# A change to a kernel

A Trainium2 kernel in raw Bass. Each change is traced through the code before it is run; then its result is given, and at the end why.

## The inputs

From the reference program:

~~~python
D_MODEL = 1024
BATCH = 1
SEQ = 256
DEPTH = 2
HEAD_DIM = 64
N_Q_HEADS = 8
N_KV_HEADS = 2
GQA_GROUP = N_Q_HEADS // N_KV_HEADS
WINDOW = 128
ROPE_THETA = 10000.0
RET_HEADS = 4
RET_QK_DIM = 128
RET_V_DIM = 2 * RET_QK_DIM
RET_CHUNK = 128
RET_THETA = 10000.0
D_FF = 4 * D_MODEL
EPS = 1e-6
ATT_Q = N_Q_HEADS * HEAD_DIM
ATT_KV = N_KV_HEADS * HEAD_DIM
RET_QK = RET_HEADS * RET_QK_DIM
RET_V = RET_HEADS * RET_V_DIM
SPLIT_SIZES = (ATT_Q, ATT_KV, ATT_KV, RET_QK, RET_QK, RET_V, RET_V, D_MODEL, D_MODEL)
W_IN = sum(SPLIT_SIZES)
SPLIT_POINTS = tuple(int(v) for v in np.cumsum(SPLIT_SIZES)[:-1])
ATT_WIDTH = D_MODEL // 2
HEAD_DIM_2 = 128
ATT_HEADS = ATT_WIDTH // HEAD_DIM_2
ROT_DIM = HEAD_DIM_2 // 4
ROPE_THETA_2 = 500000.0
MOBA_BLOCK = 256
MOBA_TOPK = 3
Q_CHUNK = 128
POOL_WIDTH = D_MODEL // 2
POOL_WINDOWS = (2, 4, 8, 16)
POOL_GROUPS = len(POOL_WINDOWS)
POOL_GROUP_W = POOL_WIDTH // POOL_GROUPS
EVEN_IN = 4 * ATT_WIDTH + 2 * POOL_WIDTH
S5_STATE = 64
def setup_inputs(seed=0):
    out = dict(first_inputs(seed))
    for name, value in second_inputs(seed + 1).items():
        if name != "x":
            out[name + "_2"] = value
    return out
def setup_inputs(seed=0):
    import zlib
    import numpy as np
    out = dict(_drawn_inputs(seed))
    spreads = {}
    factors = {'o_lam_re_2': 8.0,
     'o_b_re_2': 2.979,
     'o_b_im_2': 3.315,
     'o_c_re_2': 2.919,
     'o_c_im_2': 3.127,
     'o_glu_b_2': 8.0,
     'o_ln_b_2': 8.0}
    for name, (base, spread) in spreads.items():
        noise = np.random.default_rng([zlib.crc32(name.encode()), seed]).standard_normal(out[name].shape)
        drawn = base * np.exp(spread * noise) if base else spread * noise
        out[name] = jnp.asarray(drawn.astype(out[name].dtype))
    for name, factor in factors.items():
        out[name] = (out[name] * factor).astype(out[name].dtype)
    return out
~~~

## The kernel

This version passes the check below. Parts that the changes do not touch are left out, as marked.

~~~python
from contextlib import ExitStack
import concourse.bass as bass
import numpy as np
from concourse import mybir
F32 = mybir.dt.float32
F32R = mybir.dt.float32r
ALU = mybir.AluOpType
ACT = mybir.ActivationFunctionType
AX_X = mybir.AxisListType.X
P = 128
D = 1024
SEQ = 256
DEPTH = 2
T = SEQ // P
KD = D // P
COLS = 512
KP = 4
EPS = 1e-6
FF = 4 * D
F_GROUPS = FF // COLS
# ... lines 21 to 30 left out
POOL_PAD = 16
# ... lines 32 to 35 left out
HALF = 4
# ... lines 37 to 65 left out
E_OUT_PIECE = E_PIECE + 12
O_PIECE = E_OUT_PIECE + 4
GLU_PIECE = O_PIECE + 10
PW_PIECE = GLU_PIECE + 2
O_OUT_PIECE = PW_PIECE + 1
ALL_PIECES = O_OUT_PIECE + 4
E_USE = DEPTH * USES
E_OUT_USE = E_USE + 6
O_USE = E_OUT_USE + 2
GLU_USE = O_USE + 5
PW_USE = GLU_USE + 2
O_OUT_USE = PW_USE + 1
# ... lines 78 to 83 stand in the diff
RAW_SWITCH = O_PIECE + RAW_RING
RAW_ODD = (0, 1, 4, 0, 1, 4, 0, 1, 0, 2, 3, 1, 0)
RAW_SLOTS = [p % RAW_RING for p in range(RAW_SWITCH)] + list(RAW_ODD)
RAW_KEPT = 2
WARM, WARM_WAIT = 9, 2
SPLIT_RING = 3
AHEAD = 2
V_MIX, V_MLP, V_LRE, V_LIM, V_PSC, V_D, V_GLUB, V_LNG, V_LNB, V_ROWS = (
    0, 16, 32, 48, 64, 68, 72, 80, 84, 88)
KEPT_TABLES = ("ident", "minus_half", "odd_group_row", "odd_group_state", "stacked_eye")
LATE_TABLES = ("causal", "att2_cos", "att2_sin", "pool_first")
def shape_constants():
# ... lines 96 to 98 left out
    tabs = {"ident": np.eye(P, dtype=f), "minus_half": np.full((P, 4), -0.5)}
# ... lines 100 to 114 left out
    before = np.where(part[None, :] > part[:, None], 0.0, NEG)
# ... lines 116 to 128 left out
    order = list(KEPT_TABLES) + [n for n in tabs if n not in KEPT_TABLES + LATE_TABLES] + list(LATE_TABLES)
# ... lines 130 to 133 left out
def build_program(nc, ins, consts, where, out):
    ctx = ExitStack()
    with ctx:
        def sb(name, shape, dt=F32):
            return ctx.enter_context(nc.sbuf_tensor(name, shape, dt))
        def sem(name):
            return ctx.enter_context(nc.semaphore(name))
# ... lines 141 to 144 left out
        ident = tab("ident")
        FIRST_TABLES = where[KEPT_TABLES[-1]][1]
        raw = sb("raw", [P, RAW_KEPT, KP, COLS])
        w_hi = sb("w_hi", [P, SPLIT_RING, KP, COLS], F32R)
        w_lo = sb("w_lo", [P, SPLIT_RING, KP, COLS], F32R)
        x = sb("x_sb", [P, T, D])
        h = sb("h_sb", [P, T, D])
# ... lines 152 to 154 left out
        uT_hi = sb("uT_hi", [P, KD, SEQ], F32R)
        uT_lo = sb("uT_lo", [P, KD, SEQ], F32R)
# ... lines 157 to 180 left out
        ssq = sb("ssq", [P, NORMS, T, 2])
        mean = sb("mean", [P, NORMS, T])
        rstd = sb("rstd", [P, NORMS, T])
# ... lines 184 to 194 left out
        inv_den = sb("inv_den", [P, 2, T])
        top2 = sb("top2", [P, ATT2_HEADS, T])
        neg_top2 = sb("neg_top2", [P, ATT2_HEADS, T])
        den2 = sb("den2", [P, ATT2_HEADS, T])
        inv_den2 = sb("inv_den2", [P, ATT2_HEADS, T])
        s5_small = sb("s5_small", [P, 16, S5_TILES])
        ln_stat = sb("ln_stat", [P, T, 6])
        ln_mv = sb("ln_mv", [P, T, 2])
# ... lines 203 to 208 stand in the diff
            return max(i for i in range(p) if RAW_SLOTS[i] == RAW_SLOTS[p])
        def raw_at(p):
            slot = RAW_SLOTS[p]
            if slot < RAW_KEPT:
                return raw[:, slot, :, :]
            at = RAW_THIRD if slot == RAW_RING else ARENA + (slot - RAW_KEPT) * KP * COLS
            return arena[:, at:at + KP * COLS].rearrange("p (k n) -> p k n", k=KP)
        def area(start, *shape):
# ... lines 217 to 226 left out
        z_rv = area(3584, T, D)
        z_rg = area(5632, T, D)
        z_ga = area(7680, T, D)
        z_gb = area(9728, T, D)
# ... lines 231 to 245 left out
        g_final = area(12288, D)
        PW = POOL_PAD + SEQ
        xg = area(8192, T, D)
# ... lines 249 to 257 left out
        sq_junk = area(12288, 2 * T, 512)
# ... lines 259 to 269 left out
        g_post = [area(10240, D), area(0, D)]
        g_pre = [area(13312, D), area(11264, D)]
# ... lines 272 to 287 left out
        bank = ctx.enter_context(nc.psum_tensor("bank", [P, 8, 512], F32))
        OUT = [bank[:, 0, :], bank[:, 1, :]]
# ... lines 290 to 322 left out
        out0_done = sem("out0_done")
        out_free = [sem(f"out_free{i}") for i in range(2)]
# ... lines 325 to 327 left out
        sq_done = [sem(f"sq_done{t}") for t in range(T)]
        mean_ready = sem("mean_ready")
        rstd_ready = sem("rstd_ready")
# ... lines 331 to 421 left out
        ln_scale = sem("ln_scale")
        ln_done = sem("ln_done")
        ln_turned = sem("ln_turned")
        conv_silu = sem("conv_silu")
        drive_done = sem("drive_done")
        drive_read = sem("drive_read")
        scans_done = sem("scans_done")
        states_ready = sem("states_ready")
# ... lines 430 to 435 stand in the diff
        dve_order = sem("dve_order")
        pool_order = sem("pool_order")
        class Order:
            def __init__(self, eng, s):
                self.eng, self.sem, self.n = eng, s, 0
            def mark(self, ins):
                self.n += 1
                ins.then_inc(self.sem, 1)
            def settle(self):
                self.eng.wait_ge(self.sem, self.n)
            def link(self, ins):
                self.mark(ins)
                self.settle()
        def w_in_piece(l, g, half):
            n = AKV_WIDTH if g == AKV else COLS
            w = ins["w_in"][l].rearrange("(k p) n -> p k n", p=P)
            return w[:, half * KP:half * KP + KP, W_IN_START[g]:W_IN_START[g] + n]
        def square_piece(w, c, half):
            return w.rearrange("(k p) n -> p k n", p=P)[:, half * KP:half * KP + KP, c * COLS:(c + 1) * COLS]
        def last_piece(n):
# ... lines 456 to 464 left out
            if n < GLU_USE:
                return E_PIECE + 2 * (n - E_USE) + 1
            if n < O_OUT_USE:
                return GLU_PIECE + n - GLU_USE
            return O_OUT_PIECE + 2 * (n - O_OUT_USE) + 1
        def stat_count(n, t):
            if n in (2 * DEPTH + 2, 2 * DEPTH + 3):
                return T * (2 * DEPTH + 1) + 2 * t + n - 2 * DEPTH - 1
            return T * (n if n <= 2 * DEPTH else n - 1) + t + 1
        def tile_turns(m, t, i):
            return 4 * 4 * DEPTH + 2 * T * m + 2 * t + i + 1
        def piece_split(eng, p):
            if p in POOL_PIECES:
                eng.wait_ge(lo_pool_ready, POOL_PIECES.index(p) + 1)
            else:
                eng.wait_ge(lo_ready, p + 1 - sum(i < p for i in POOL_PIECES))
        def whole(eng, n, t):
            if t == 0:
                eng.wait_ge(out0_done, n + 1)
            else:
                eng.wait_ge(piece_used, last_piece(n) + 1)
        def rotate_pairs(eng, o, l, t, tmp, between=lambda part: None):
            for g in (RQ, RK):
                eng.wait_ge(out_free[t], l * USES + g + 1)
# ... lines 489 to 504 left out
            eng.tensor_tensor(zp[:, :, :, 1], ap[:, :, :, 1], bp[:, :, :, 1], ALU.add).then_inc(rot_done[t], 1)
            eng.wait_ge(rot_done[t], l + 1)
        def rotate_halves(eng, o, l, t, tmp):
            for g in (AQ, AKV):
                eng.wait_ge(out_free[t], l * USES + g + 1)
# ... lines 510 to 523 left out
            for e, op in ((0, ALU.subtract), (1, ALU.add)):
# ... lines 525 to 533 left out
        def _(sp):
            def rows_of_x(half, landed):
                to = slice(half * COLS, (half + 1) * COLS)
                for t in range(T):
                    sp.dma_start(x[:, t, to], ins["x"][0, t * P:(t + 1) * P, to]).then_inc(landed[t], 16)
# ... lines 539 to 576 left out
            for l in range(DEPTH):
# ... lines 578 to 586 left out
                for f in range(-2, F_GROUPS):
                    if l == DEPTH - 1 and f == 0:
                        for t in range(T):
                            sp.wait_ge(out_free[t], l * USES + USE_UP)
# ... lines 591 to 613 left out
            sp.dma_start(g_post[0], ins["post_norm_g_2"][0].partition_broadcast(P)).then_inc(gpost_landed[0], 16)
# ... lines 615 to 629 left out
            for c in range(2):
                for half in range(2):
                    load(square_piece(ins["o_w_out_2"][0], c, half))
                if c == 0:
                    sp.wait_ge(states_ready, HALF)
                    sp.dma_start(g_post[1], ins["post_norm_g_2"][1].partition_broadcast(P)).then_inc(gpost_landed[1], 16)
            assert n[0] == ALL_PIECES
            for half in range(2):
                to = slice(half * COLS, (half + 1) * COLS)
                sp.wait_ge(x_final, half + 1)
                sp.dma_start(out[0, 0:P, to], x[:, 0, to]).then_inc(stored, 16)
            for i, to in enumerate(LAST_COLUMNS):
                sp.wait_ge(x_final, 2 + i + 1)
                sp.dma_start(out[0, P:2 * P, to], x[:, 1, to]).then_inc(stored, 16)
            sp.wait_ge(stored, 16 * 5)
        @block.tensor
        def _(pe):
            def piece_ready(p):
                piece_split(pe, p)
            def out_ready(n, t):
                if n > 0:
                    pe.wait_ge(out_free[t], n)
# ... lines 652 to 694 left out
            def tokens_out(n, p0, pieces, in_hi, in_lo, width=COLS, turn=None, halves=(0, 1), rows_ready=None,
                           banks=OUT, banks_free=None, amid=None):
                for i in range(pieces):
                    p = p0 + i
                    if turn is None:
                        pe.wait_ge(hi_ready, p + 1)
                    else:
                        piece_ready(p)
                    if rows_ready is not None:
                        pe.wait_ge(cat_lo, rows_ready[i])
                    s = p % SPLIT_RING
                    for t in range(T):
                        if i == 0 and banks_free is None:
                            out_ready(n, t)
                        elif i == t == 0:
                            banks_free()
                        at = slice(t * P, (t + 1) * P)
                        k0 = halves[i] * KP
                        parts = [(banks[t][:, 0:width], in_hi[:, k0 + kk, at], in_lo[:, k0 + kk, at],
                                  w_hi[:, s, kk, 0:width], w_lo[:, s, kk, 0:width], False) for kk in range(KP)]
                        waits = rows_turned(turn, k0) if turn is not None and t == 0 else {}
                        if turn is None and t == 0:
                            last = products_upper(parts, p, i == 0, i == pieces - 1)
                        else:
                            last = products(parts, i == 0, i == pieces - 1, amid=amid if i == t == 0 else None, **waits)
                        if t == 0 and i == pieces - 1:
                            last.then_inc(out0_done, 1)
                    last.then_inc(piece_used, 1)
# ... lines 723 to 835 left out
            pe.transpose(bank[:, 5, 0:V_MLP], rows[0:V_MLP, :], ident[0:V_MLP, 0:V_MLP]).then_inc(vec_turned, 1)
            def turn_vectors():
                pe.wait_ge(rows_landed, 16 * 8)
                pe.wait_ge(vec_ready, 1)
                pe.transpose(bank[:, 5, 0:V_ROWS], rows[0:V_ROWS, :], ident[0:V_ROWS, 0:V_ROWS]).then_inc(vec_turned, 1)
                pe.wait_ge(dt_spread, 1)
                pe.transpose(bank[:, 4, 0:S5_TILES], dt_rows[:, :, :].rearrange("s g p -> s (g p)"),
                             ident[0:S5_TILES, 0:S5_TILES]).then_inc(vec_turned, 1)
# ... lines 844 to 1048 left out
            for l in range(DEPTH):
# ... lines 1050 to 1064 left out
                tokens_out(l * USES + USE_YA + 1, l * PIECES + PIECE_A + 1, 1, uT_hi, uT_lo, banks=YA_BANKS,
                           banks_free=lambda: pe.wait_ge(r_ready, 2 * l + 2))
# ... lines 1067 to 1133 left out
            for t in range(T):
                out_ready(E_OUT_USE + 1, t)
                for i in range(2):
# ... lines 1137 to 1140 left out
                    parts = [(OUT[t], uT_hi[:, k0 + kk, at], uT_lo[:, k0 + kk, at], w_hi[:, s, kk, :], w_lo[:, s, kk, :], False)
# ... lines 1142 to 1148 left out
            for b in range(2):
                for j in range(HALF):
                    last = pe.transpose(bank[:, 2 + 3 * b, j * P:(j + 1) * P], c_pad[:, b, j, :], ident)
# ... lines 1152 to 1154 left out
            def turn_drive_matrices():
                for b in range(2):
                    pe.wait_ge(turned_lo, tile_turns(1, 0, b))
                    for j in range(HALF):
                        last = pe.transpose(TILE_T[0][b][:, j * P:(j + 1) * P],
                                            b_pad[:, b, 4 * j:4 * j + 4, :].rearrange("p s i -> p (s i)"), ident)
                    last.then_inc(s5_turned, 1)
            mixer_first(1, O_USE + SU, O_PIECE + 2 * SU, after_turn=turn_drive_matrices)
            def turn_su():
                pe.wait_ge(s5_mats, 5)
                for b in range(2):
                    for j in (2 * b, 2 * b + 1):
                        for t in range(T):
                            if b == 0 and j == 0:
                                pe.wait_ge(out_free[t], O_USE + SU + 1)
                            c = (j % 2) * SEQ + t * P
                            last = pe.transpose(SU_T[b][:, c:c + P], su_rows[:, t, j * P:(j + 1) * P], ident)
                    last.then_inc(su_turned, 1)
            def drive(j):
# ... lines 1174 to 1177 left out
                for b in range(2):
                    for q in range(4):
                        rows_q = slice(32 * q, 32 * q + 32)
# ... lines 1181 to 1193 left out
            def convolve(j, groups=range(TAP_GROUPS)):
# ... lines 1195 to 1197 left out
                if j % 2 == 0 and groups[0] == 0:
                    pe.wait_ge(out_free[j // 2], O_USE + GD + 1)
                for a in groups:
                    for q in range(4):
                        last = pe.matmul(OUT[j // 2][32 * q:32 * q + 32, (j % 2) * SEQ:(j % 2 + 1) * SEQ], taps(a, 4 * j + q),
# ... lines 1203 to 1206 left out
            def block_out(p, blocks, banks, in_hi, in_lo, first, rows_ready):
                s = p % SPLIT_RING
                for kk in blocks:
                    rows_ready(kk)
                    for j in range(HALF):
                        at = slice(j * P, (j + 1) * P)
# ... lines 1213 to 1219 left out
            features_out(O_USE + CA, O_PIECE + 2 * CA, 2, hT_hi, hT_lo,
                         after={(0, 0): turn_su, (0, 2): lambda: drive(0)})
            features_out(O_USE + CB, O_PIECE + 2 * CB, 2, hT_hi, hT_lo,
                         after={(0, 0): lambda: drive(1)})
            features_out(O_USE + GC, O_PIECE + 2 * GC, 2, hT_hi, hT_lo,
                         after={(0, 0): lambda: drive(2), (0, 1): lambda: outputs(0)})
            features_out(O_USE + GD, O_PIECE + 2 * GD, 2, hT_hi, hT_lo,
# ... lines 1227 to 1237 left out
            block_out(GLU_PIECE, (0,), GLU_BANKS, y_hi, uT_hi, True, y_rows)
            pe.wait_ge(conv_taken, 2)
            for t in range(T):
                for j in range(HALF):
                    last = pe.transpose(bank[:, 4 + t, j * P:(j + 1) * P], conv_out[:, j, t * P:(t + 1) * P], ident)
                last.then_inc(conv_turned, 1)
            block_out(GLU_PIECE, (1, 2), GLU_BANKS, y_hi, uT_hi, False, y_rows)
            piece_ready(GLU_PIECE + 1)
            block_out(GLU_PIECE + 1, (0,), OUT, y_hi, uT_hi, True, y_rows)
            outputs(3)
            block_out(GLU_PIECE + 1, (1,), OUT, y_hi, uT_hi, False, y_rows)
            pe.wait_ge(ln_done, T)
            for j in range(HALF):
                for t in range(T):
                    c = (j % 2) * SEQ + t * P
                    last = pe.transpose(bank[:, 4 + j // 2, c:c + P], conv_tok[:, t, j * P:(j + 1) * P], ident)
                if j % 2:
                    last.then_inc(ln_turned, 1)
            block_out(GLU_PIECE + 1, (2,), OUT, y_hi, uT_hi, False, y_rows)
            block_out(GLU_PIECE, (3,), GLU_BANKS, y_hi, uT_hi, False, y_rows)
            block_out(GLU_PIECE + 1, (3,), OUT, y_hi, uT_hi, False, y_rows)
            piece_ready(PW_PIECE)
            block_out(PW_PIECE, range(KP), PW_BANKS, hT_hi[:, HALF:KD, :], hT_lo[:, HALF:KD, :], True,
                      lambda kk: pe.wait_ge(cat_lo, 4 + kk // 2 + 1))
            for c in range(2):
                tokens_out(O_OUT_USE + c, O_OUT_PIECE + 2 * c, 2, uT_hi, uT_lo, rows_ready=(4 + 2 + 2, 4 + 2 + 4))
        @block.scalar
        def _(act):
            order = Order(act, act_order)
            copy = ACT.Copy
            def split(p):
                if p >= ALL_PIECES:
                    return
                n = AKV_WIDTH if p < DEPTH * PIECES and p % PIECES in (2 * AKV, 2 * AKV + 1) else COLS
                act.wait_ge(raw_landed[RAW_SLOTS[p]], 16 * raw_uses(p))
                if p >= SPLIT_RING:
                    act.wait_ge(piece_used, p - SPLIT_RING + 1)
                act.activation(w_hi[:, p % SPLIT_RING, :, 0:n], raw_at(p)[:, :, 0:n], copy).then_inc(hi_ready, 1)
            def step(p):
                split(p + AHEAD)
            def evacuate(n, dst, func=copy, scale=None, between=None):
                for t in range(2):
                    if t and between is not None:
                        between()
                    whole(act, n, t)
                    d = dst(t)
                    act.activation(d, OUT[t][:, 0:int(np.prod(d.shape[1:]))] if len(d.shape) == 2 else
                                   OUT[t].rearrange("p (a b) -> p a b", b=d.shape[2]),
                                   func, scale=1.0 if scale is None else scale(t)).then_inc(out_free[t], 1)
            def squares(n, t, c):
                act.activation(h[:, t, c * COLS:(c + 1) * COLS], x[:, t, c * COLS:(c + 1) * COLS], ACT.Square, scale=D ** -0.5,
                               accum_out=ssq[:, n, t, c:c + 1]).then_inc(sq_done[t], 1)
            def turn_hi(ph, gain=None, scale=1.0, banks=range(4)):
                for i in banks:
                    act.wait_ge(turned, 4 * ph + i + 1)
                    if gain is None:
                        last = act.activation(hT_hi[:, 2 * i:2 * i + 2, :], ROWS_T[i].rearrange("p (k t) -> p k t", k=2), copy, scale=scale)
                    else:
                        for k in (2 * i, 2 * i + 1):
                            last = act.activation(hT_hi[:, k, :], ROWS_T[i][:, (k % 2) * SEQ:(k % 2 + 1) * SEQ], copy,
                                                  scale=vec[:, gain + k:gain + k + 1])
# ... lines 1299 to 1313 left out
            for k in range(2, 4):
                last = act.activation(hT_hi[:, k, :], ROWS_T[1][:, (k % 2) * SEQ:(k % 2 + 1) * SEQ], copy,
                                      scale=vec[:, V_MIX + k:V_MIX + k + 1])
# ... lines 1317 to 1338 left out
            def window(l, g):
# ... lines 1340 to 1357 left out
                if 7 <= g < 7 + PAIRS:
                    i = g - 7
                    act.wait_ge(pv_done, l * PAIRS + i + 1)
                    act.activation(uT_hi[:, i, :], bank[:, 3, 0:SEQ], copy).then_inc(oT_hi, 1)
                if 5 <= g < 5 + PAIRS:
                    n = l * PAIRS + g - 5
                    act.wait_ge(top_ready, n + 1)
                    for e in range(2):
                        for t in range(T):
                            p_at = probs[:, e, 0:P] if t == 0 else probs[:, e, P:3 * P]
                            act.activation(p_at, p_at, ACT.Exp, bias=neg_top[:, e, t:t + 1], accum_out=den[:, e, t:t + 1])
                    act.activation(sink_exp[:, :, :], sink_gap[:, :, :], ACT.Exp).then_inc(exp_done, 1)
                if g in (9, 10):
                    t = g - 9
                    act.wait_ge(ret_done, 2 * l + t + 1)
                    for hd in range(RET_HEADS):
                        src = bank[:, ((6, 7), (2, 5))[t][hd // 2], (hd % 2) * RET_V:(hd % 2 + 1) * RET_V]
                        last = act.activation(h[:, t, hd * RET_V:(hd + 1) * RET_V], src, ACT.Square,
                                              accum_out=ret_ss[:, t, hd:hd + 1])
                    last.then_inc(ret_sq, 1)
            def group_out(l, g):
                n = l * USES + g
                def full(t):
                    return rstd[:, 2 * l, t:t + 1]
                def half(t):
                    return half_rstd[:, l, t:t + 1]
                if g == RQ:
                    for t in range(T):
                        if t:
                            step(l * PIECES + 2 * g + 1)
                        act.wait_ge(rstd_ready, stat_count(2 * l, t))
                        whole(act, n, t)
                        act.activation(z_ret[:, t, 0:512], OUT[t], copy, scale=full(t)).then_inc(out_free[t], 1)
# ... lines 1391 to 1399 left out
                elif g in (RG0, RG1):
                    for t in range(T):
                        whole(act, n, t)
                        act.activation(rg_tanh[:, t, :], OUT[t], ACT.Tanh, scale=half(t)).then_inc(tanh_ready, 1)
# ... lines 1404 to 1407 left out
            def mlp_upper(l, f):
                for b in range(2):
# ... lines 1410 to 1416 left out
                    act.activation(uT_hi[:, k:k + 2, :].rearrange("p k t -> p (k t)"), sq_buf[:, b, :], copy).then_inc(up_hi, 1)
            for l in range(DEPTH):
# ... lines 1419 to 1436 left out
                for c in range(2):
# ... lines 1438 to 1441 left out
                    for t in range(T):
                        act.wait_ge(out_free[t], l * USES + USE_O + c + 1)
# ... lines 1444 to 1448 left out
                for f in range(F_GROUPS):
# ... lines 1450 to 1452 left out
                    if l == DEPTH - 1 and f in (F_GROUPS - 3, F_GROUPS - 2):
                        act.wait_ge(s5_angles, 2)
                        table = (s5_sin, s5_cos)[f - (F_GROUPS - 3)][:, :, :].rearrange("p s t -> p (s t)")
                        act.activation(table, table, ACT.Sin, scale=TWO_PI).then_inc(s5_tables, 1)
# ... lines 1457 to 1468 left out
            def gained_squares(t, c):
                act.wait_ge(xg_ready, 2 * t + c + 1)
                act.activation(final_junk[:, 2 * t + c, :], xg[:, t, c * COLS:(c + 1) * COLS], ACT.Square, scale=D ** -0.5,
                               accum_out=ssq[:, fin + 1, t, c:c + 1]).then_inc(sq_done[t], 1)
# ... lines 1473 to 1484 left out
            for t in range(T):
                act.activation(x[:, t, :], xg[:, t, :], copy, scale=rstd[:, fin, t:t + 1]).then_inc(final_scaled, 1)
# ... lines 1487 to 1505 left out
            for hd in range(ATT2_HEADS):
                act.wait_ge(top2_ready, hd + 1)
                for t in range(T):
                    p_at = probs2[:, hd, 0:P] if t == 0 else probs2[:, hd, P:3 * P]
                    last = act.activation(p_at, p_at, ACT.Exp, bias=neg_top2[:, hd, t:t + 1], accum_out=den2[:, hd, t:t + 1])
                last.then_inc(exp2_done, 1)
            act.activation(silu_first[:, :], ident[:, 0:1], ACT.Silu)
# ... lines 1513 to 1520 left out
            for i in (2, 3):
                cat_upper(cat_tmp_ready, i - 1, uT_hi[:, 2 * i:2 * i + 2, :], mix_tmp[:, 2 * i:2 * i + 2, :])
            step(p + 11)
            evacuate(E_USE + 5, lambda t: gate_a[:, 2 * t:2 * t + 2, :], ACT.Silu)
            for i in (0, 1):
                cat_upper(cat_tmp_ready, 2 + i + 1, uT_hi[:, 2 * i:2 * i + 2, :], mix_tmp[:, 2 * i:2 * i + 2, :])
            def post_squares(norm, n, piece, late=()):
                for c in range(2):
                    for i in ((0,), (1, 2, 3))[c]:
                        if piece + i + AHEAD not in late:
                            step(piece + i)
                    for t in range(T):
                        whole(act, n + c, t)
                        act.activation(sq_junk[:, 2 * t + c, :], OUT[t], ACT.Square, scale=D ** -0.5,
                                       accum_out=ssq[:, norm, t, c:c + 1]).then_inc(sq_done[t], 1)
            def even_squares(t, c):
                whole(act, E_OUT_USE + c, t)
                act.activation(sq_junk[:, 2 * t + c, :], OUT[t], ACT.Square, scale=D ** -0.5,
                               accum_out=ssq[:, 2 * DEPTH + 2, t, c:c + 1]).then_inc(sq_done[t], 1)
# ... lines 1540 to 1550 left out
            split(O_PIECE + 1)
# ... lines 1552 to 1556 left out
            act.activation(c_mat[:, 1, :, :].rearrange("p j c -> p (j c)"), bank[:, 2, :], copy, scale=-1.0).then_inc(s5_mats, 1)
            act.wait_ge(s5_turned, 2)
            act.activation(c_mat[:, 2, :, :].rearrange("p j c -> p (j c)"), bank[:, 5, :], copy, scale=-1.0).then_inc(s5_mats, 1)
# ... lines 1560 to 1563 left out
            p = O_PIECE
# ... lines 1565 to 1584 left out
            step(p + 2 * GD)
            act.wait_ge(conv_gated, 1)
            evacuate(O_USE + GD, lambda t: gate_d[:, 2 * t:2 * t + 2, :], ACT.Silu, between=lambda: step(O_PIECE + 2 * GD + 1))
# ... lines 1588 to 1590 left out
            act.activation(conv_out[:, 0:2, :].rearrange("p j t -> p (j t)"), OUT[0], copy).then_inc(conv_taken, 1)
            y_upper(2)
            act.wait_ge(conv_done, 2)
            act.activation(conv_out[:, 2:4, :].rearrange("p j t -> p (j t)"), OUT[1], copy).then_inc(conv_taken, 1)
            y_upper(3)
            def glu_gate():
                for b in range(2):
                    whole(act, GLU_USE + 1, b)
                    for j in (2 * b, 2 * b + 1):
                        last = act.activation(glu_s[:, j, :], OUT[b][:, (j % 2) * SEQ:(j % 2 + 1) * SEQ], ACT.Sigmoid,
                                              bias=vec[:, V_GLUB + HALF + j:V_GLUB + HALF + j + 1])
                    last.then_inc(out_free[b], 1)
            for b in range(2):
                act.wait_ge(ln_turned, b + 1)
                for j in (2 * b, 2 * b + 1):
                    last = act.activation(conv_act[:, j, :], bank[:, 4 + b, (j % 2) * SEQ:(j % 2 + 1) * SEQ], ACT.Silu,
                                          scale=vec[:, V_LNG + j:V_LNG + j + 1], bias=vec[:, V_LNB + j:V_LNB + j + 1])
                last.then_inc(conv_silu, 1)
                act.wait_ge(conv_silu, b + 1)
                act.activation(hT_hi[:, HALF + 2 * b:HALF + 2 * b + 2, :], conv_act[:, 2 * b:2 * b + 2, :], copy).then_inc(cat_hi, 1)
            step(GLU_PIECE + 1)
            glu_gate()
            for i in range(2):
                cat_upper(cat_tmp_ready, 4 + i + 1, uT_hi[:, 2 * i:2 * i + 2, :], cat_tmp[:, 2 * i:2 * i + 2, :])
            step(PW_PIECE)
# ... lines 1616 to 1622 stand in the diff
            def split(p):
                if p >= ALL_PIECES or p in POOL_PIECES:
                    return
                n = AKV_WIDTH if p < DEPTH * PIECES and p % PIECES in (2 * AKV, 2 * AKV + 1) else COLS
                s = p % SPLIT_RING
                dve.wait_ge(hi_ready, p + 1)
                dve.tensor_tensor(w_lo[:, s, :, 0:n], raw_at(p)[:, :, 0:n], w_hi[:, s, :, 0:n].bitcast(F32),
                                  ALU.subtract).then_inc(lo_ready, 1)
            def step(p):
                split(p + AHEAD)
            def row_mean(n, t):
                dve.wait_ge(sq_done[t], 2 * n + 2)
                dve.scalar_tensor_tensor(out=mean[:, n, t:t + 1], in0=ssq[:, n, t, 0:1], scalar=EPS, in1=ssq[:, n, t, 1:2],
                                         op0=ALU.add, op1=ALU.add).then_inc(mean_ready, 1)
            def turn_lo(ph, gain=None, scale=1.0, banks=range(4)):
                for i in banks:
                    dve.wait_ge(turned_hi, 4 * ph + i + 1)
                    for k in (2 * i, 2 * i + 1):
                        last = dve.scalar_tensor_tensor(
                            out=hT_lo[:, k, :], in0=ROWS_T[i][:, (k % 2) * SEQ:(k % 2 + 1) * SEQ],
                            scalar=scale if gain is None else vec[:, gain + k:gain + k + 1],
                            in1=hT_hi[:, k, :].bitcast(F32), op0=ALU.mult, op1=ALU.subtract)
                    last.then_inc(turned_lo, 1)
            def tile_lo(m, t, i):
                dve.wait_ge(turned_hi, tile_turns(m, t, i))
                to = slice(KP * i, KP * i + KP)
                dve.tensor_tensor(hT_lo[:, to, t * P:(t + 1) * P], TILE_T[t][i].rearrange("p (k t) -> p k t", k=KP),
                                  hT_hi[:, to, t * P:(t + 1) * P].bitcast(F32), ALU.subtract).then_inc(turned_lo, 1)
            def split_half(p, part):
                s, k = p % SPLIT_RING, slice(part * KP // 2, (part + 1) * KP // 2)
# ... lines 1653 to 1668 left out
            def half_lower(p, half, upper, count, done):
                k = slice(half * KP // 2, (half + 1) * KP // 2)
# ... lines 1671 to 1682 left out
            def softmax(l, i):
# ... lines 1684 to 1687 left out
                for e in range(2):
                    ins_ = dve.scalar_tensor_tensor(out=probs[:, e, :], in0=bank[:, 6 + e, 0:384], scalar=float(HEAD) ** -0.5,
                                                    in1=tab("window"), op0=ALU.mult, op1=ALU.add)
# ... lines 1691 to 1696 left out
                order.link(dve.tensor_reduce(top[:, :, 1], probs[:, :, P:3 * P], AX_X, ALU.max))
                s = sink[:, l, 2 * i:2 * i + 2].unsqueeze(2).broadcast_to([P, 2, T])
                order.link(dve.tensor_tensor(top[:, :, :], top[:, :, :], s, ALU.max))
# ... lines 1700 to 1702 left out
                order.link(dve.tensor_tensor(den_all[:, :, :], den[:, :, :], sink_exp[:, :, :], ALU.add))
                order.link(dve.reciprocal(inv_den[:, :, :], den_all[:, :, :]))
# ... lines 1705 to 1709 left out
            def retention_out(l, t):
                dve.wait_ge(ret_sq, 2 * l + t + 1)
                dve.tensor_scalar(ret_ms[:, t, :], ret_ss[:, t, :], 4.0 / RET_V, 4.0 * EPS, ALU.mult, ALU.add).then_inc(ret_mean, 1)
                dve.wait_ge(ret_scale, 2 * l + t + 1)
                for hd in range(RET_HEADS):
                    at = slice(hd * RET_V, (hd + 1) * RET_V)
# ... lines 1716 to 1756 left out
            def gated(c, z, n, t, banks=OUT):
                whole(dve, n, t)
                at = slice(c * COLS, (c + 1) * COLS)
                dve.scalar_tensor_tensor(out=z[:, t, at], in0=z[:, t, at], scalar=1.0, in1=banks[t],
                                         op0=ALU.add, op1=ALU.mult).then_inc(out_free[t], 1)
            def mlp_square(l, f):
                n = l * USES + USE_UP + f
                for b in range(2):
# ... lines 1765 to 1768 left out
                    dve.tensor_tensor(halves, UP_PAIR[b][:, :, 0:SEQ], halves, ALU.add).then_inc(out_free[b], 1)
                    dve.wait_ge(out_free[b], n + 1)
# ... lines 1771 to 1804 left out
            def final_means(t):
                dve.wait_ge(sq_done[t], 2 * (fin + 1) + 2)
# ... lines 1807 to 1812 left out
            def final_rows(t):
                dve.wait_ge(rstd_ready, stat_count(fin + 1, t))
# ... lines 1815 to 1824 left out
            for l in range(DEPTH):
# ... lines 1826 to 1835 left out
                dve.wait_ge(rstd_ready, stat_count(2 * l, T - 1))
                dve.tensor_scalar(half_rstd[:, l, :], rstd[:, 2 * l, :], 0.5, None, ALU.mult).then_inc(half_ready, 1)
                for g in range(W_IN_GROUPS):
# ... lines 1839 to 1848 left out
                    if g in (RG0, RG1):
                        for t in range(T):
                            dve.wait_ge(tanh_ready, 4 * l + 2 * (g - RG0) + t + 1)
                            dve.scalar_tensor_tensor(out=z_rg[:, t, (g - RG0) * COLS:(g - RG0 + 1) * COLS], in0=rg_tanh[:, t, :],
                                                     scalar=1.0, in1=OUT[t], op0=ALU.add, op1=ALU.mult).then_inc(out_free[t], 1)
# ... lines 1854 to 1858 left out
                for c in range(2):
# ... lines 1860 to 1862 left out
                    for t in range(T):
                        gated(c, z_gb, n, t)
                        dve.wait_ge(out_free[t], n + 1)
                        at = slice(c * COLS, (c + 1) * COLS)
                        dve.tensor_tensor(h[:, t, at], z_ga[:, t, at], z_gb[:, t, at], ALU.add).then_inc(m_ready, 1)
                turn_lo(4 * l + 2, scale=0.5)
                for c in range(2):
                    step(p + PIECE_O + 2 * c)
                    step(p + PIECE_O + 2 * c + 1)
                    for t in range(T):
                        whole(dve, l * USES + USE_O + c, t)
                        at = slice(c * COLS, (c + 1) * COLS)
                        dve.tensor_tensor(x[:, t, at], OUT[t], x[:, t, at], ALU.add).then_inc(out_free[t], 1)
# ... lines 1876 to 1878 left out
                dve.wait_ge(mean_ready, stat_count(2 * l + 1, T - 1))
# ... lines 1880 to 1935 left out
            def rotate_second(g, t):
                dve.wait_ge(out_free[t], E_USE + g + 1)
# ... lines 1938 to 1949 left out
                dve.tensor_tensor(z2, r[2], r[3], ALU.add).then_inc(rope2_done, 1)
# ... lines 1951 to 1953 left out
            dve.reciprocal(s5_small[:, 7, :], s5_small[:, 6, :]).then_inc(s5_inv, 1)
# ... lines 1955 to 1969 left out
            for hd in range(ATT2_HEADS):
                dve.wait_ge(scores2_done, hd + 1)
                dve.scalar_tensor_tensor(out=probs2[:, hd, :], in0=TURN[hd][:, 0:384], scalar=float(P) ** -0.5,
                                         in1=tab("causal"), op0=ALU.mult, op1=ALU.add).then_inc(scores2_read, 1)
# ... lines 1974 to 1992 left out
            for b in range(2):
                dve.wait_ge(pool_done, b + 1)
                dve.wait_ge(out_free[b], E_USE + 5)
# ... lines 1996 to 2005 left out
            for b in range(2):
                dve.wait_ge(pv2_done, 2)
                dve.wait_ge(out_free[b], E_USE + 6)
# ... lines 2009 to 2012 left out
            def post_gain(n, i, t, c):
                at = slice(c * COLS, (c + 1) * COLS)
                dve.wait_ge(sq_done[t], 2 * n + c + 1)
                if c == 1:
                    row_mean(n, t)
                dve.tensor_tensor(h[:, t, at], OUT[t], g_post[i][:, at], ALU.mult).then_inc(out_free[t], 1)
            def post_add(n, use, t, ready):
                dve.wait_ge(rstd_ready, stat_count(n, t))
                dve.wait_ge(out_free[t], use + 2)
                for half in range(2):
                    to = slice(half * COLS, (half + 1) * COLS)
                    dve.scalar_tensor_tensor(out=x[:, t, to], in0=h[:, t, to], scalar=rstd[:, n, t:t + 1],
                                             in1=x[:, t, to], op0=ALU.mult, op1=ALU.add).then_inc(ready, 1)
            def pre_rows(t):
                dve.wait_ge(rstd_ready, stat_count(2 * DEPTH + 3, t))
# ... lines 2028 to 2035 left out
            for t in range(T):
                post_gain(n, 0, t, 0)
            step(E_OUT_PIECE + 2)
            post_gain(n, 0, 0, 1)
            post_add(n, E_OUT_USE, 0, post_ready)
# ... lines 2041 to 2043 left out
            post_gain(n, 0, 1, 1)
            post_add(n, E_OUT_USE, 1, post_ready)
# ... lines 2046 to 2049 left out
            p = O_PIECE
# ... lines 2051 to 2057 left out
            def turn_back(j):
# ... lines 2059 to 2069 left out
                order.mark(dve.tensor_tensor(x_re, x_re, im, ALU.add))
# ... lines 2071 to 2073 left out
            def scan(j):
                for q in range(4):
                    decay = decays[:, 4 * j + q:4 * j + q + 1].broadcast_to([P, SEQ])
                    for v in s5_x[j % 2]:
                        last = dve.tensor_tensor_scan(v[:, q, :], decay, v[:, q, :], 0.0, ALU.mult, ALU.add)
                last.then_inc(scans_done, 1)
            def outputs(j):
                dve.wait_ge(y_done, j + 1)
                dve.scalar_tensor_tensor(out=y_sum, in0=su[:, j, :], scalar=vec[:, V_D + j:V_D + j + 1],
                                         in1=bank[:, 2, 0:SEQ], op0=ALU.mult, op1=ALU.add).then_inc(y_ready, 1)
            def y_lower(j):
# ... lines 2085 to 2087 left out
                dve.tensor_tensor(uT_hi[:, j, :], y_sum, y_hi[:, j, :].bitcast(F32), ALU.subtract).then_inc(y_lo, 1)
# ... lines 2089 to 2092 left out
            order.link(dve.tensor_copy(decays, s5_small[:, 2, :]))
# ... lines 2094 to 2113 left out
            for t in range(T):
                dve.wait_ge(conv_turned, t + 1)
                order.link(dve.bn_stats(ln_stat[:, t, :], bank[:, 4 + t, :]))
                order.link(dve.bn_aggr(ln_mv[:, t, :], ln_stat[:, t, :]))
            dve.tensor_scalar(ln_var[:, :], ln_mv[:, :, 1], EPS, None, ALU.add).then_inc(ln_var_ready, 1)
# ... lines 2119 to 2125 left out
            for b in range(2):
                at = slice(HALF + 2 * b, HALF + 2 * b + 2)
# ... lines 2128 to 2130 left out
            for b in range(2):
                whole(dve, GLU_USE, b)
                for j in (2 * b, 2 * b + 1):
                    last = dve.scalar_tensor_tensor(out=glu_a[:, j, :], in0=GLU_BANKS[b][:, (j % 2) * SEQ:(j % 2 + 1) * SEQ],
                                                    scalar=vec[:, V_GLUB + j:V_GLUB + j + 1], in1=gate_c[:, j, :],
                                                    op0=ALU.add, op1=ALU.mult)
                last.then_inc(out_free[b], 1)
            step(GLU_PIECE + 1)
            for b in range(2):
                dve.wait_ge(out_free[b], GLU_USE + 2)
                at = slice(2 * b, 2 * b + 2)
                dve.tensor_tensor(cat_tmp[:, at, :], glu_a[:, at, :], glu_s[:, at, :], ALU.mult).then_inc(cat_tmp_ready, 1)
            for i in range(2):
                cat_lower(8 + 2 + i + 1, uT_lo[:, 2 * i:2 * i + 2, :], uT_hi[:, 2 * i:2 * i + 2, :], cat_tmp[:, 2 * i:2 * i + 2, :])
            for b in range(2):
                whole(dve, PW_USE, b)
                at = slice(2 * b, 2 * b + 2)
                dve.tensor_tensor(cat_tmp[:, HALF + 2 * b:HALF + 2 * b + 2, :].rearrange("p k t -> p (k t)"), PW_BANKS[b],
                                  gate_d[:, at, :].rearrange("p k t -> p (k t)"), ALU.mult).then_inc(out_free[b], 1)
            step(PW_PIECE)
            for i in range(2, 4):
                cat_lower(8 + 2 + i + 1, uT_lo[:, 2 * i:2 * i + 2, :], uT_hi[:, 2 * i:2 * i + 2, :], cat_tmp[:, 2 * i:2 * i + 2, :])
            n = 2 * DEPTH + 4
            step(O_OUT_PIECE)
# ... lines 2155 to 2170 stand in the diff
            def inverse_root(dst, src, n, done):
                pool.tensor_tensor(dst, src, tab("minus_half")[:, 0:n], ALU.pow).then_inc(done, 1)
            def inverse_roots(n, t, norms):
                pool.wait_ge(mean_ready, stat_count(n, t))
                inverse_root(rstd[:, n:n + norms, t], mean[:, n:n + norms, t], norms, rstd_ready)
            def row_scale(n):
                for t in range(T):
                    inverse_roots(n, t, 1)
            def state_space_turns():
# ... lines 2180 to 2184 left out
                order.link(pool.tensor_tensor(s[13], lam_im, lam_im, ALU.mult))
                pool.tensor_tensor(s[6], s[5], s[13], ALU.add).then_inc(s5_den, 1)
                order.link(pool.tensor_scalar(s[1], s[1], TO_TURNS, None, ALU.mult))
                order.link(pool.tensor_scalar(s[3], s[1], 4097.0, None, ALU.mult))
                order.link(pool.tensor_tensor(s[4], s[3], s[1], ALU.subtract))
                order.link(pool.tensor_tensor(s[3], s[3], s[4], ALU.subtract))
                pool.tensor_tensor(s[4], s[1], s[3], ALU.subtract).then_inc(s5_turns, 1)
                pool.wait_ge(s5_turns, 1)
            def pool_means():
                pool.wait_ge(pool_zero, 1)
                for b in range(2):
                    pool.wait_ge(out_free[b], E_USE + 4)
                pool.wait_ge(qk2_turned, 4)
                order.link(pool.tensor_tensor(pool_s1[:, :, 1:PW], pool_in[:, :, 1:PW], pool_in[:, :, 0:PW - 1], ALU.add))
                order.link(pool.tensor_tensor(pool_s2[:, :, 3:PW], pool_s1[:, 1:4, 3:PW], pool_s1[:, 1:4, 1:PW - 2], ALU.add))
                order.link(pool.tensor_tensor(pool_s1[:, 2:4, 7:PW], pool_s2[:, 1:3, 7:PW], pool_s2[:, 1:3, 3:PW - 4], ALU.add))
                order.link(pool.tensor_tensor(pool_s2[:, 2, 15:PW], pool_s1[:, 3, 15:PW], pool_s1[:, 3, 7:PW - 8], ALU.add))
                pool.wait_ge(piece_used, E_PIECE)
                for g, w in enumerate(POOL_WINDOWS):
                    win = (pool_s1[:, 0, :], pool_s2[:, 0, :], pool_s1[:, 2, :], pool_s2[:, 2, :])[g]
                    first = tab("pool_first")[:, g * POOL_PAD:(g + 1) * POOL_PAD]
                    at, late = slice(POOL_PAD, 2 * POOL_PAD), slice(2 * POOL_PAD, PW)
                    order.mark(pool.tensor_scalar(pool_m[:, g, POOL_PAD:SEQ], win[:, late], 1.0 / w, None, ALU.mult))
# ... lines 2208 to 2211 left out
            def state_space_matrices():
# ... lines 2213 to 2219 left out
                order.link(pool.tensor_tensor(s[9], s[2], s5_sin[:, :, 1], ALU.mult))
                order.link(pool.tensor_scalar(s[8], s[8], -1.0, None, ALU.add))
# ... lines 2222 to 2224 left out
                order.link(pool.tensor_tensor(s[13], s[8], lam_im, ALU.mult))
                order.mark(pool.tensor_tensor(s[10], s[10], s[11], ALU.add))
                order.link(pool.tensor_tensor(s[12], s[12], s[13], ALU.subtract))
                order.mark(pool.tensor_tensor(s[10], s[10], s[7], ALU.mult))
                order.link(pool.tensor_tensor(s[12], s[12], s[7], ALU.mult))
# ... lines 2230 to 2234 left out
                order.link(pool.tensor_tensor(b_bar[:, 2, :, :], b_bar[:, 2, :, :], b_bar[:, 3, :, :], ALU.add))
# ... lines 2236 to 2241 left out
            def stack_taps(stack, a0):
                blocks = stack.shape[1]
                at = slice(a0 * channels, a0 * channels + blocks)
                pool.tensor_tensor(stack, tab("stacked_eye").unsqueeze(1).broadcast_to([P, blocks, TAP_ROWS]),
                                   conv_w[:, at].unsqueeze(2).broadcast_to([P, blocks, TAP_ROWS]), ALU.mult).then_inc(taps_ready, 1)
            def gate_conv():
                for b in range(2):
                    pool.wait_ge(out_free[b], O_USE + CB + 1)
# ... lines 2250 to 2265 left out
            row_scale(0)
            pool.wait_ge(const_landed, 16)
            pool.wait_ge(vec_ready, 3)
            for l in range(DEPTH):
                rotate_pairs(pool, order, l, 1, z_gb)
                rotate_halves(pool, order, l, 1, z_gb)
                for t in range(T):
                    pool.wait_ge(ret_mean, 2 * l + t + 1)
                    order.link(pool.tensor_tensor(ret_rstd[:, t, :], ret_ms[:, t, :], tab("minus_half")[:, 0:RET_HEADS], ALU.pow))
                    pool.tensor_scalar(ret_rstd[:, t, :], ret_rstd[:, t, :], rstd[:, 2 * l, t:t + 1], None, ALU.mult)\
                        .then_inc(ret_scale, 1)
                row_scale(2 * l + 1)
                if l == DEPTH - 1:
                    state_space_turns()
                if l < DEPTH - 1:
                    row_scale(2 * l + 2)
# ... lines 2282 to 2285 left out
            pool.wait_ge(out_free[1], E_USE + 2)
# ... lines 2287 to 2294 left out
            pool.wait_ge(piece_used, O_PIECE)
            pool.wait_ge(turned_lo, tile_turns(1, T - 1, 1))
            stack_taps(stack_b[:, :, :], 5)
            stack_taps(stack_c[:, :, :], 7)
            def split(p):
                pool.wait_ge(hi_ready, p + 1)
                pool.tensor_tensor(w_lo[:, p % SPLIT_RING, :, :], raw_at(p),
                                   w_hi[:, p % SPLIT_RING, :, :].bitcast(F32), ALU.subtract).then_inc(lo_pool_ready, 1)
            for p in POOL_PIECES[:2]:
                split(p)
            turn_states(0)
            gate_conv()
            turn_states(1)
            split(POOL_PIECES[2])
            for j in range(2, HALF):
# ... lines 2310 to 2316 stand in the diff
    rows[:CONV_K] = dw[0]
    rows = rows.reshape(TAP_GROUPS, TAPS, dw.shape[2] // TAP_ROWS, TAP_ROWS)
    return np.ascontiguousarray(rows.transpose(1, 3, 0, 2).reshape(P, P))
def kernel(**inputs):
    import concourse.bacc as bacc
    from concourse.bass_utils import run_bass_kernel_spmd
    nc = bacc.Bacc("TRN2", target_bir_lowering=False, num_devices=1, dynamic_dma_scratch_size=SCRATCH)
    arrays, ins = {}, {}
    for name in inputs:
# ... lines 2326 to 2329 left out
        ins[name] = nc.dram_tensor(f"in_{name}", a.shape, mybir.dt.from_np(a.dtype), kind="ExternalInput").ap()
# ... lines 2331 to 2337 left out
~~~

## The check

Each version is built for the chip and then run in the instruction-level simulator with its race detector on. The run must end, and the outputs must be finite and agree with the reference within bounds. A version can fail by a data race, a semaphore race, a deadlock, NaN or inf, wrong values, a read of memory that it has not written, or a refusal by the build. The simulator fills memory that was never written with NaN and refuses most reads of bytes that still belong to an earlier tile. The race detector takes semaphore waits and drains, with what follows from them, as order. Queue order serves between TensorE's matmuls and transposes, except in the row-tile case below; on another engine it does not order a compute instruction's write after an earlier compute instruction's read, whatever the distance. It also counts as data races, when nothing orders them, two engines on one PSUM bank and 32-partition quadrant, reads included; two matmuls from different row tiles of one tiling mode into one bank and quadrant; and two Pool instructions in which different Q7 cores both read or both write the same 16 partitions, the cores being counted from each operand's start partition. A wait on an engine's compute instruction covers its earlier compute instructions. Most reads of SBUF or PSUM bytes last written under another tensor's name are refused, padding included.

## Change 1, to the kernel above

~~~diff
--- before.py
+++ after.py
@@ -78,6 +78,7 @@
 SU, CA, CB, GC, GD = range(5)
 O_START = (0, 1024, 1536, 512, 2048)
 NORMS = 2 * DEPTH + 5
+ROW_HALVES = (slice(0, COLS), slice(COLS, D))
 LAST_COLUMNS = (slice(0, COLS), slice(COLS, COLS + SEQ), slice(COLS + SEQ, D))
 POOL_PIECES = (O_PIECE + 4, O_PIECE + 5, GLU_PIECE)
 RAW_RING = 4
@@ -203,6 +204,8 @@
         ln_var = sb("ln_var", [P, T])
         ln_rstd = sb("ln_rstd", [P, T])
         silu_first = sb("silu_first", [P, 1])
+        first_sum = sb("first_sum", [P, T])
+        last_rms = sb("last_rms", [P, T])
         def raw_uses(p):
             return RAW_SLOTS[:p + 1].count(RAW_SLOTS[p])
         def raw_before(p):
@@ -430,6 +433,8 @@
         y_done = sem("y_done")
         y_ready = sem("y_ready")
         glu_ready = sem("glu_ready")
+        last_first = sem("last_first")
+        last_root = sem("last_root")
         x_final = sem("x_final")
         stored = sem("stored")
         act_order = sem("act_order")
@@ -1616,7 +1621,20 @@
             for i in range(2, 4):
                 cat_upper(out_free[i - 2], PW_USE + 1, uT_hi[:, 2 * i:2 * i + 2, :], cat_tmp[:, 2 * i:2 * i + 2, :])
             step(O_OUT_PIECE)
-            post_squares(2 * DEPTH + 4, O_OUT_USE, O_OUT_PIECE, late=(O_OUT_PIECE + 2,))
+            act.activation(silu_first[:, :], ident[:, 0:1], ACT.Sqrt)
+            n = 2 * DEPTH + 4
+            for c in range(2):
+                if c == 1:
+                    step(O_OUT_PIECE + 1)
+                for t in range(T):
+                    whole(act, O_OUT_USE + c, t)
+                    act.activation(sq_junk[:, 2 * t + c, :], OUT[t], ACT.Square, scale=D ** -0.5,
+                                   accum_out=ssq[:, n, t, c:c + 1]).then_inc(sq_done[t], 1)
+                    if c == 1:
+                        act.wait_ge(sq_done[t], 2 * n + 2)
+                        act.wait_ge(last_first, t + 1)
+                        act.activation(last_rms[:, t:t + 1], ssq[:, n, t, 1:2], ACT.Sqrt, bias=first_sum[:, t:t + 1])\
+                           .then_inc(last_root, 1)
         @block.vector
         def _(dve):
             order = Order(dve, dve_order)
@@ -2155,16 +2173,18 @@
             dve.wait_ge(gpost_landed[1], 16)
             for t in range(T):
                 post_gain(n, 1, t, 0)
+                dve.tensor_scalar(first_sum[:, t:t + 1], ssq[:, n, t, 0:1], EPS, None, ALU.add).then_inc(last_first, 1)
             for i in range(1, 4):
                 step(O_OUT_PIECE + i)
-            post_gain(n, 1, 0, 1)
-            post_add(n, O_OUT_USE, 0, x_final)
-            post_gain(n, 1, 1, 1)
-            dve.wait_ge(rstd_ready, stat_count(n, 1))
-            dve.wait_ge(out_free[1], O_OUT_USE + 2)
-            for to in LAST_COLUMNS:
-                dve.scalar_tensor_tensor(out=x[:, 1, to], in0=h[:, 1, to], scalar=rstd[:, n, 1:2], in1=x[:, 1, to],
-                                         op0=ALU.mult, op1=ALU.add).then_inc(x_final, 1)
+            for t in range(T):
+                whole(dve, O_OUT_USE + 1, t)
+                dve.tensor_tensor(h[:, t, COLS:D], OUT[t], g_post[1][:, COLS:D], ALU.mult).then_inc(out_free[t], 1)
+                dve.wait_ge(last_root, t + 1)
+                dve.wait_ge(out_free[t], O_OUT_USE + 2)
+                order.link(dve.reciprocal(rstd[:, n, t:t + 1], last_rms[:, t:t + 1]))
+                for to in (LAST_COLUMNS if t else ROW_HALVES):
+                    dve.scalar_tensor_tensor(out=x[:, t, to], in0=h[:, t, to], scalar=rstd[:, n, t:t + 1], in1=x[:, t, to],
+                                             op0=ALU.mult, op1=ALU.add).then_inc(x_final, 1)
         @block.gpsimd
         def _(pool):
             order = Order(pool, pool_order)
@@ -2310,7 +2330,6 @@
                 turn_states(j)
             pool.wait_ge(ln_var_ready, 1)
             inverse_root(ln_rstd[:, :], ln_var[:, :], T, ln_scale)
-            row_scale(2 * DEPTH + 4)
 OUT_SHAPE = (1, SEQ, D)
 def stacked_taps(dw):
     rows = np.zeros((TAP_GROUPS * TAPS, dw.shape[2]), dw.dtype)
~~~

### Trace

1. The hunks in order.
 - A constant `ROW_HALVES` holds two 512-column slices.
 - New SBUF tensors `first_sum` and `last_rms`, each [P, 2] fp32.
 - New semaphores `last_first` and `last_root`.
 - Scalar queue: `post_squares(2 * DEPTH + 4, ...)` is replaced by a warming Sqrt into `silu_first`, an inline square loop over c and t on `OUT[t]`, and a Sqrt into `last_rms`.
 - Vector queue: `first_sum` is computed after each c = 0 gain. The c = 1 `post_gain` and `post_add` give way to a loop with `whole`, a product, a reciprocal into `rstd`, and the adds into x.
 - Pool queue: `row_scale(2 * DEPTH + 4)` is removed.

2. Weight pieces on the scalar queue. The old call had `late=(O_OUT_PIECE + 2,)`, so i = 0 was skipped, and i = 1, 2, 3 called `step`. `step(O_OUT_PIECE + 1)` splits piece +3. The steps for i = 2 and 3 reach +4 and +5, where `if p >= ALL_PIECES` returns, since `ALL_PIECES = O_OUT_PIECE + 4`. Piece +2 comes from the retained `step(O_OUT_PIECE)`. The new `if c == 1: step(O_OUT_PIECE + 1)` supplies piece +3. No split is lost.

3. Does the warming Sqrt overwrite `silu_first` unordered with the earlier Silu write? Between them the scalar queue runs `act.wait_ge(conv_silu, b + 1)`, a wait on its own later instruction, and a wait on an engine's compute instruction covers its earlier compute instructions. Its input `ident[:, 0:1]` is the same operand the earlier Silu read. This is ordered.

4. The statistic, with n = 8. For c = 0, `post_gain(n, 1, t, 0)` first does `dve.wait_ge(sq_done[t], 2 * n + c + 1)`, which is 17. The increment is on the square that writes `ssq[:, 8, t, 0:1]`, so `first_sum` reads landed bytes. It increments `last_first` to 1, then 2. The scalar queue waits for `sq_done[t]` at 18, its own second square, then `last_first` at t + 1, and reads `ssq[..., 1:2]` and `first_sum` as a [P, 1] bias. The value is sqrt(s1 + s0 + EPS), whose reciprocal is the row scale that the removed Pool power gave. Both new tensors are written under their own names before they are read.

5. Can the waits form a cycle? The vector queue issues both `first_sum` instructions before the c = 1 loop. They need only c = 0 squares, which precede the c = 1 squares on the scalar queue. `last_root` reaches 1 after the t = 0 root, and 2 after the t = 1 root; neither root needs the c = 1 product. TensorE's second use waits for `out_free[t]`, supplied by the c = 0 gains. Piece +3's lower half comes from the vector `step(O_OUT_PIECE + 1)`, ahead of the loop. No cycle appears.

6. Removed waits in the vector loop. Old c = 1 `post_gain` contained `dve.wait_ge(sq_done[t], 2 * n + 1 + 1)`, which is 18: the scalar square of `OUT[t]` had finished before the vector engine read that bank. `row_mean` waited for the same value. The new loop begins with `whole(dve, O_OUT_USE + 1, t)` and at once does `dve.tensor_tensor(h[:, t, COLS:D], OUT[t], ...)`. `whole` waits for `out0_done` at n + 1 for t = 0, or for `piece_used` for t = 1. Both are TensorE increments.

7. Is the scalar square of the same bank ordered by anything else? At t = 0, c = 1 the scalar queue does `whole(act, O_OUT_USE + 1, 0)`, on the same `out0_done` value, and then reads `OUT[0]`, bank 0, all 128 partitions. The vector engine's previous waits are the `hi_ready` for piece +3, incremented before the c = 1 squares, and `sq_done` at 17 for each t, from c = 0 squares. Neither covers the c = 1 square. Conversely, the scalar queue waits for `last_first`, which is incremented by instructions before the vector product, and waits for it only after the square is issued. So neither order is established: one TensorE completion releases both engines onto bank 0.

8. At t = 1, the vector queue has waited for `last_root` at 1. That is the t = 0 root, issued before the t = 1 square, so the bank 1 square is not covered. `whole` at t = 1 again gives only `piece_used`. `dve.wait_ge(last_root, t + 1)`, which would cover the square, stands after the product that reads the bank. The same overlap repeats on bank 1.

9. Does read against read matter? The Trainium skill's page on PSUM states that ScalarE and VectorE reading one bank and quadrant together raise `PSUM_COLLISION`, reads against reads included, with wrong data for the readers. The check also counts it as a data race.

10. Remaining places. `rstd[:, n, t:t + 1]` is written by the vector engine and settled by `order.link` before the adds use it. The h columns are settled by `out_free[t]` at `O_OUT_USE + 2`. `x_final` rises 2 for t = 0 and 3 for t = 1, as the stores expect: waits 1, 2, then 3, 4, 5. Removing the Pool row scale leaves no printed waiter for its `rstd_ready` count. The two new tensors hold 16 bytes per partition. Sqrt with a pointer bias and SBUF operands is a legal scalar instruction.

11. Weighing. The sums, counts and stores hold, and nothing printed blocks the build or stalls the run. The unordered pair on banks 0 and 1 exists on every schedule, since both reads hang on the same TensorE event and no wait joins them. The forecast is a PSUM bank conflict between the scalar square and the vector product of the second column half.

Verdict before the run: it fails with a data race (chance of passing: 4 in 100).

### Result

The version failed with a data race.

~~~text
PsumBankConflict: PSUM bank conflict (core 0): Activation READ(bank) and the earlier DVE READ(bank) both use PSUM bank 0, partitions 0-31, and nothing orders them: the earlier instruction is DVE instruction #813 and engine Activation is only synchronized with DVE instructions through #812.
Prior Instruction I-9210 : DVE TensorTensor wait:S[out0_done]>=70 out=[dt.float32@h_sb_set+512:[[2048, 128], [1, 512]]] in=[dt.float32@bank_set:[[4096, 128], [1, 512]], dt.float32@arena_set+512:[[24124, 128], [1, 512]]] op=AluOpType.mult  update:S[out_free0]++1
Current Instruction I-7730 : ACT Activation wait:S[out0_done]>=70 out=[dt.float32@arena_set+12800:[[24124, 128], [1, 512]], dt.float32@ssq_set+33:[[36, 128], [1, 1]]] in=[dt.float32@bank_set:[[4096, 128], [1, 512]], 0, 0.03125, 0] func=ActivationFunctionType.Square  update:S[sq_done0]++1
~~~

## Trying a fix

Steps 6 to 8 already found this. I-9210 is the vector product of the c = 1 loop at t = 0, and I-7730 is the scalar square of `OUT[0]`. Both wait only for `out0_done` at 70, and DVE order reaches #812, one before #813. Bank 1 repeats it.

~~~diff
--- before.py
+++ after.py
@@ -2178,5 +2178,5 @@
                 step(O_OUT_PIECE + i)
             for t in range(T):
-                whole(dve, O_OUT_USE + 1, t)
+                dve.wait_ge(sq_done[t], 2 * n + 2)
                 dve.tensor_tensor(h[:, t, COLS:D], OUT[t], g_post[1][:, COLS:D], ALU.mult).then_inc(out_free[t], 1)
                 dve.wait_ge(last_root, t + 1)
~~~

With n = 8 the product waits for `sq_done[t]` at 18, the c = 1 square of that bank. That square itself follows `whole`, so TensorE's writes stay covered. Both banks are closed. The vector work that the square needs is issued earlier, so no cycle appears, and no count or space changes. The remaining risk is a fault the conflict hid, such as the accuracy of the Sqrt path or the reuse of `silu_first`. Chance of passing: 92 in 100.

The patched version passed the check.

The run confirms that waiting for `sq_done[t]` at 18 clears both banks in the simulator; the patched version was not run on a chip. It cures the fault and adds no more order than needed: the product may still run beside the root, and the whole change stays. Moving `dve.wait_ge(last_root, t + 1)` above the product would also cover the square, but would give up that overlap.

## Why change 1 failed

The rule is in the message and the check, and the Trainium skill's PSUM page agrees: ScalarE and VectorE must not read one bank and quadrant together, and the matmul's completion orders neither reader after the other. Before the change, `dve.wait_ge(sq_done[t], 2 * n + c + 1)` in `post_gain` kept them apart. On a chip the readers' data would be at risk when the reads overlap; it was not run there.

The trace in hindsight. The trace's forecast was right. Steps 6 and 7 decided it, and they hold: the dropped `sq_done` wait, then one TensorE count releasing both readers. The recounts hold too: norm 8, `sq_done` 17 and 18, `x_final` 2 plus 3, 16 bytes of new tensors per partition. The failing run reports only bank 0 at t = 0. The bank 1 pair of step 8 follows from the same lines by way of `piece_used`, but no run reported it; the patched version waits for `sq_done[t]` at both t, so that pair is ordered as well.

To carry over. When a helper call is inlined or its wait is swapped for a wait on the producing matmul, check whether the dropped wait also kept two engines apart on one PSUM bank and quadrant, since unordered accesses by two engines can collide there, reads against reads included.
